# A change to a kernel

A Trainium2 kernel in Tile for eight cores. Each change is traced through the code before it is run; then its result is given, and at the end why.

## The inputs

From the reference program:

~~~python
D_MODEL = 2048
BATCH = 1
SEQ = 512
DEPTH = 1
GRID_W = 64
N_MIXERS = 2
N_NA_LAYERS = (DEPTH + N_MIXERS - 1) // N_MIXERS
N_MLA_LAYERS = DEPTH // N_MIXERS
RMS_EPS = 1e-6
NA_HEADS = 16
NA_HEAD_DIM = 128
NA_WIDTH = NA_HEADS * NA_HEAD_DIM
NA_KH_MAX = 8
NA_KW = 16
MLA_HEADS = 16
Q_LORA_RANK = 512
KV_LORA_RANK = 512
QK_NOPE_DIM = 128
QK_ROPE_DIM = 64
QK_HEAD_DIM = QK_NOPE_DIM + QK_ROPE_DIM
V_HEAD_DIM = 128
MLA_WIDTH = MLA_HEADS * V_HEAD_DIM
MLA_IN_DIM = Q_LORA_RANK + KV_LORA_RANK + QK_ROPE_DIM + MLA_WIDTH
ROPE_THETA = 10000.0
Q_BLOCK = 128
kernel_name = "hybrid_na_mla_sandwich_encoder"
_drawn_inputs = setup_float32
def setup_float32(seed: int = 0) -> dict:
    key = jax.random.key(0)
    ks = jax.random.split(key, 13)
    def w(k, shape, fan_in):
        return jax.random.normal(k, shape, jnp.float32) * fan_in ** -0.5
    def gain(k, shape):
        return 1.0 + 0.05 * jax.random.normal(k, shape, jnp.float32)
    return {
        "x": jax.random.normal(ks[0], (BATCH, SEQ, D_MODEL), jnp.float32),
        "norm_pre": gain(ks[1], (DEPTH, D_MODEL)),
        "norm_post": gain(ks[2], (DEPTH, D_MODEL)),
        "na_w_in": w(ks[3], (N_NA_LAYERS, D_MODEL, 4 * NA_WIDTH), D_MODEL),
        "na_rpb": 0.1 * jax.random.normal(ks[4], (N_NA_LAYERS, NA_HEADS, 2 * NA_KH_MAX - 1, 2 * NA_KW - 1), jnp.float32),
        "na_w_out": w(ks[5], (N_NA_LAYERS, NA_WIDTH, D_MODEL), NA_WIDTH),
        "mla_w_in": w(ks[6], (N_MLA_LAYERS, D_MODEL, MLA_IN_DIM), D_MODEL),
        "mla_q_norm": gain(ks[7], (N_MLA_LAYERS, Q_LORA_RANK)),
        "mla_w_q_b": w(ks[8], (N_MLA_LAYERS, Q_LORA_RANK, MLA_HEADS * QK_HEAD_DIM), Q_LORA_RANK),
        "mla_kv_norm": gain(ks[9], (N_MLA_LAYERS, KV_LORA_RANK)),
        "mla_w_kv_b": w(ks[10], (N_MLA_LAYERS, KV_LORA_RANK, MLA_HEADS * (QK_NOPE_DIM + V_HEAD_DIM)), KV_LORA_RANK),
        "mla_w_out": w(ks[11], (N_MLA_LAYERS, MLA_WIDTH, D_MODEL), MLA_WIDTH),
    }
def setup_float32(seed=0):
    import zlib
    import numpy as np
    out = dict(_drawn_inputs(seed))
    spreads = {}
    factors = {}
    for name, (base, spread) in spreads.items():
        noise = np.random.default_rng([zlib.crc32(name.encode()), seed]).standard_normal(out[name].shape)
        drawn = base * np.exp(spread * noise) if base else spread * noise
        out[name] = jnp.asarray(drawn.astype(out[name].dtype))
    for name, factor in factors.items():
        out[name] = (out[name] * factor).astype(out[name].dtype)
    return out
def setup_inputs():
    return {k: jnp.asarray(v).astype(jnp.bfloat16) for k, v in setup_float32(0).items()}
~~~

## The kernel

This version passes the check below.

~~~python
import ml_dtypes
import numpy as np
import concourse.bass as bass
from concourse import mybir
BF = mybir.dt.bfloat16
F32 = mybir.dt.float32
ACT = mybir.ActivationFunctionType
ALU = mybir.AluOpType
SHARD8 = ("core_a", "core_b", "hbm")
KT = 16
SCALE = 128 ** -0.5
def input_shard_spec():
    return {
        "na_rpb": (None, SHARD8, None, None),
        "na_w_out": (None, None, SHARD8),
        "norm_post": (None, SHARD8),
    }
def mask_table():
    m = np.zeros((2, 8, 8, 4, 8, 8), np.float32)
    for h in range(2):
        for i in range(8):
            for jm in range(4):
                for j in range(8):
                    d = jm * 8 + j - (h * 8 + i)
                    if not 0 <= d <= 15:
                        m[h, :, i, jm, :, j] = 1e30
    return m.reshape(128, 256)
def flip_table():
    f = np.zeros((64, 128), np.float32)
    for p in range(128):
        qr, i = p // 8 % 8, p % 8
        f[(7 - qr) * 8 + 7 - i, p] = -1.0
    return f
def kernel(tc, ins, outs):
    nc = tc.nc
    x, w, wo, out = ins["x"], ins["na_w_in"], ins["na_w_out"], outs[0]
    rb, gpre, gpost = ins["na_rpb"][0], ins["norm_pre"], ins["norm_post"]
    bf16 = ml_dtypes.bfloat16
    const_mask = nc.inline_tensor(mask_table().astype(bf16), name="const_mask")
    const_flip = nc.inline_tensor(flip_table().astype(bf16), name="const_flip")
    const_eye = nc.inline_tensor(np.eye(128).astype(bf16), name="const_eye")
    with tc.sbuf_pool(name="sb", bufs=1) as sb, tc.psum_pool(name="ps", bufs=1) as ps, tc.manual_schedule():
        def bank(name, dt=F32, shape=(128, 512), tag="acc"):
            return ps.tile(list(shape), dt, name=name, tag=tag, bufs=6 if tag == "acc" else 2)
        eye = sb.tile([128, 128], BF, name="eye")
        g16 = sb.tile([16, 128], BF, name="g16")
        nc.gpsimd.dma_start(out=g16[:], in_=gpre[0].rearrange("(j p) -> j p", p=128))
        nc.gpsimd.dma_start(out=eye[:], in_=const_eye[:])
        pids = {nc.scalar: nc.scalar.partition_id(), nc.gpsimd: nc.gpsimd.partition_id()}
        xT = [sb.tile([128, 4, 512], BF, name=f"xT{i}", tag="x", bufs=4) for i in range(4)]
        for k0, nk in ((0, 1), (1, 1), (2, 2), (4, 2), (6, 2), (8, 2), (10, 2), (12, 2), (14, 2)):
            nc.sync.dma_start_transpose(out=xT[k0 // 4][:, k0 % 4:k0 % 4 + nk], in_=x[0, :, k0 * 128:(k0 + nk) * 128])
        def w_load(s, ns, k0, nk, eng=nc.gpsimd):
            t = sb.tile([128, nk, ns, 256], BF, name=f"W{s}_{k0}")
            for i in range(ns):
                eng.dma_start(
                    out=t[:, :, i],
                    in_=w[0, k0 * 128:(k0 + nk) * 128, bass.ds(pids[eng] * 256 + (s + i) * 2048, 256)].rearrange("(b p) n -> p b n", p=128))
            for i in range(ns):
                W[s + i] += [t[:, b, i] for b in range(nk)]
        W = [[], [], [], []]
        for k0, nk in ((0, 1), (1, 1), (2, 2)):
            w_load(0, 2, k0, nk, nc.scalar)
        for k0, nk in ((4, 2), (6, 2), (8, 4), (12, 4)):
            w_load(0, 2, k0, nk)
        ones = sb.tile([128, 128], BF, name="ones")
        nc.vector.memset(ones[:], 1.0 / 2048.0)
        wsrc = sb.tile([128, 512], BF, name="wsrc")
        nc.vector.memset(wsrc[:], 0.0)
        eps = sb.tile([128, 1], F32, name="eps")
        nc.vector.memset(eps[:], 1e-6)
        nc.scalar.preload_act_table_set("natural_log_exp_and_others")
        warm = bank("warm", tag="s")
        for i in range(7):
            nc.tensor.matmul(warm[:], ones[:], wsrc[:], start=True, stop=True)
        gt_ps = bank("gtps", BF, (128, KT), "s")
        nc.tensor.transpose(gt_ps[:], g16[:], eye[0:16, 0:16])
        for i in range(2):
            nc.tensor.matmul(warm[:], ones[:], wsrc[:], start=True, stop=True)
        gT = sb.tile([128, KT], F32, name="gT")
        nc.vector.tensor_copy(gT[:], gt_ps[:])
        G = sb.tile([64, 713], BF, name="G")
        nc.sync.dma_start(out=G[:, 0:706], in_=bass.AP(rb.tensor, rb.offset, [[31, 8], [1, 8], [1, 706]]))
        flip = sb.tile([64, 128], BF, name="flip")
        nc.sync.dma_start(out=flip[:], in_=const_flip[:])
        mk = sb.tile([128, 256], BF, name="mk")
        nc.sync.dma_start(out=mk[:], in_=const_mask[:])
        hT = sb.tile([128, KT, 512], BF, name="hT")
        sq = sb.tile([128, KT, 512], BF, name="sq")
        s2 = sb.tile([128, 8, 512], BF, name="s2", tag="s2wo")
        s4 = sb.tile([128, 4, 512], BF, name="s4")
        nb = sb.tile([128, 2, 256], F32, name="nb")
        nbac = sb.tile([128, 2, 128], F32, name="nbac")
        qk_ps = [bank(f"qkps{i}") for i in range(4)]
        ss_ps = bank("ssps", tag="s")
        gps = bank("gps", F32, (128, 2, 192), "s")
        def qk_mm(k):
            for s in range(2):
                for hd in range(2):
                    nc.tensor.matmul(qk_ps[s * 2 + hd][:], W[s][k][:, hd * 128:(hd + 1) * 128], hT[:, k],
                                     start=(k == 0), stop=(k == KT - 1))
        for k in range(KT):
            perm = xT[k // 4][:, k % 4].rearrange("p (r m j) -> p m r j", r=8, m=8)
            nc.vector.tensor_scalar(hT[:, k].rearrange("p (m r j) -> p m r j", m=8, r=8), perm, gT[:, k:k + 1], None, ALU.mult)
            nc.scalar.activation(sq[:, k].rearrange("p (m r j) -> p m r j", m=8, r=8), perm, ACT.Square)
            if k < 12 and k % 2:
                i = k // 2
                nc.gpsimd.tensor_add(s2[:, i], sq[:, k - 1], sq[:, k])
                if i % 2:
                    nc.gpsimd.tensor_add(s4[:, i // 2], s2[:, i - 1], s2[:, i])
                    s, k0 = ((3, 0), (3, 8), (2, 0))[i // 2]
                    w_load(s, 1, k0, 8)
                    if i == 5:
                        w_load(2, 1, 8, 8)
            if k < KT - 1:
                qk_mm(k)
            if k == 13:
                nc.vector.tensor_add(s4[:, 3], s4[:, 0], s4[:, 1])
                nc.vector.tensor_add(s2[:, 6], sq[:, 12], sq[:, 13])
            if k == 14:
                nc.vector.tensor_add(s2[:, 7], s4[:, 3], s4[:, 2])
            if k == 12:
                for hd in range(2):
                    rhs = G[:, hd * 465:hd * 465 + 248].rearrange("p (k c) -> p k c", c=31)[:, :, 0:24]
                    nc.tensor.matmul(gps[:, hd], flip[:], rhs, start=True, stop=True)
        parts = [s2[:, 7], s2[:, 6], sq[:, 14], sq[:, 15]]
        for i, p in enumerate(parts):
            nc.tensor.matmul(ss_ps[:], ones[:], p, start=(i == 0), stop=(i == len(parts) - 1))
        qk_mm(KT - 1)
        for hd in range(2):
            for h in range(2):
                P = slice(h * 64, h * 64 + 64)
                gv = gps[P, hd].rearrange("p (k u j) -> p u k j", u=3, j=8)
                mv = mk[P, :].rearrange("p (u k j) -> p u k j", u=4, k=8)
                dst = nb[P, hd].rearrange("p (u k j) -> p u k j", u=4, k=8)
                nc.vector.tensor_add(dst[:, h:h + 3], mv[:, h:h + 3], gv)
                nc.vector.tensor_copy(dst[:, 3 - 3 * h], mv[:, 3 - 3 * h])
                u0 = 1 - h
                nc.vector.tensor_copy(nbac[P, hd].rearrange("p (u k j) -> p u k j", u=2, k=8), gv[:, u0:u0 + 2])
        R = sb.tile([128, 512], F32, name="R")
        lnr = sb.tile([128, 512], F32, name="lnr")
        nc.scalar.activation(lnr[:], ss_ps[:], ACT.Ln, bias=eps[:])
        nc.scalar.activation(R[:], lnr[:], ACT.Exp, scale=-0.5)
        nc.scalar.preload_act_table_set("exp_and_others")
        WO = sb.tile([128, KT, 256], BF, name="WO", tag="s2wo")
        nc.sync.dma_start(out=WO[:], in_=wo[0].rearrange("(b p) n -> p b n", p=128))
        gp = sb.tile([128, 256], BF, name="gp")
        nc.sync.dma_start(out=gp[:], in_=gpost[0:1, :].to_broadcast([128, 256]))
        xr = []
        for g in range(4):
            t = sb.tile([128, 2048], BF, name=f"xr{g}", tag="x", bufs=4)
            xv = x[0].rearrange("(r g h j) n -> g h r j n", r=8, g=4, h=2)
            for h in range(2):
                nc.sync.dma_start(out=t[h * 64:(h + 1) * 64], in_=xv[g, h])
            xr.append(t)
        qT, kT = [], []
        for hd in range(2):
            t = sb.tile([128, 512], BF, name=f"qT{hd}")
            nc.vector.scalar_tensor_tensor(t[:], qk_ps[hd][:], -SCALE, R[:], ALU.mult, ALU.mult)
            qT.append(t)
            t = sb.tile([128, 512], BF, name=f"kT{hd}")
            nc.vector.tensor_mul(t[:], qk_ps[2 + hd][:], R[:])
            kT.append(t)
        rp = sb.tile([128, 4], F32, name="rp")
        junk = sb.tile([128, 128], F32, name="junk")
        zps = [bank(f"zp{hd}") for hd in range(2)]
        zr = sb.tile([128, 2, 512], BF, name="zr")
        th = sb.tile([128, 2, 512], BF, name="th")
        u = sb.tile([128, 2, 512], BF, name="u")
        def z_mm(hd):
            for k in range(KT):
                nc.tensor.matmul(zps[hd][:], W[3][k][:, hd * 128:(hd + 1) * 128], hT[:, k], start=(k == 0), stop=(k == KT - 1))
        rs = sb.tile([128, 8], F32, name="rs")
        mn = sb.tile([128, 8], F32, name="mn")
        rc = sb.tile([128, 8], F32, name="rc")
        S, E, P, PT = [], {}, {}, []
        def s_mm(hd, b, sp):
            if b < 3:
                q0 = 64 + 128 * b
                nc.tensor.matmul(sp[:, b % 2], qT[hd][:, q0:q0 + 128], kT[hd][:, 128 * b:128 * b + 256], start=True, stop=True)
            else:
                nc.tensor.matmul(sp[0:64, 1, 0:128], qT[hd][:, 0:64], kT[hd][:, 0:128], start=True, stop=True)
                nc.tensor.matmul(sp[64:128, 1, 0:128], qT[hd][:, 448:512], kT[hd][:, 384:512], start=True, stop=True)
        def soft_a(c):
            hd, b = divmod(c, 4)
            n, bias = (256, nb[:, hd]) if b < 3 else (128, nbac[:, hd])
            t = sb.tile([128, n], F32, name=f"tn{c}")
            nc.vector.tensor_tensor_reduce(t[:], bias, S[c // 2][:, b % 2, 0:n], 1.0, 3e38, ALU.add, ALU.min, mn[:, c:c + 1])
            p = sb.tile([128, n], BF, name=f"p{c}")
            nc.scalar.activation(p[:], t[:], ACT.Exp, bias=mn[:, c:c + 1], scale=-1.0, accum_out=rs[:, c:c + 1])
            E[c] = p
        def soft_b(c):
            nc.vector.reciprocal(rc[:, c:c + 1], rs[:, c:c + 1])
            nc.vector.tensor_scalar(E[c][:], E[c][:], rc[:, c:c + 1], None, ALU.mult)
            P[divmod(c, 4)] = E[c]
        def pt_mm(hd):
            pt_ps = bank("ptps", BF, (128, 8, 128))
            for b in range(3):
                for a in range(2):
                    nc.tensor.transpose(pt_ps[:, b * 2 + a], P[hd, b][:, a * 128:(a + 1) * 128], eye[:])
            nc.tensor.transpose(pt_ps[:, 6], P[hd, 3][:], eye[:])
            pt = sb.tile([128, 7, 128], BF, name=f"pt{hd}")
            nc.scalar.copy(pt[:], pt_ps[:, 0:7])
            PT.append(pt)
        def gate(hd):
            nc.scalar.activation(th[:, hd], zr[:, hd], ACT.Tanh, scale=0.5)
            nc.vector.scalar_tensor_tensor(u[:, hd], th[:, hd], 1.0, zr[:, hd], ALU.add, ALU.mult)
        z_mm(0)
        for hd in range(2):
            for pair in range(2):
                S.append(bank(f"sp{hd}{pair}", F32, (128, 2, 256), "acc" if hd else "s"))
                for b in (2 * pair, 2 * pair + 1):
                    s_mm(hd, b, S[-1])
        z_mm(1)
        for g in range(4):
            nc.vector.tensor_tensor_reduce(junk[:], R[:, g * 128:(g + 1) * 128], eye[:], 1.0, 0.0, ALU.mult, ALU.add, rp[:, g:g + 1])
        for c in range(10):
            if c < 8:
                soft_a(c)
            if c == 5:
                nc.vector.tensor_mul(zr[:, 0], zps[0][:], R[:])
            if c >= 2:
                soft_b(c - 2)
        nc.vector.tensor_mul(zr[:, 1], zps[1][:], R[:])
        gate(0)
        v = sb.tile([128, 4, 256], BF, name="v")
        GT = [sb.tile([128, 8, 256], BF, name=f"GT{g}") for g in range(4)]
        Y = [sb.tile([128, 8, 136], F32, name=f"Y{g}") for g in range(4)]
        vps = {}
        def v_mm(g, k0, k1):
            if k0 == 0:
                vps[g] = bank(f"vp{g}")
            for k in range(k0, k1):
                nc.tensor.matmul(vps[g][:, 0:256], hT[:, k, g * 128:(g + 1) * 128], W[2][k], start=(k == 0), stop=(k == KT - 1))
            if k1 == KT:
                nc.scalar.mul(v[:, g], vps[g][:, 0:256], rp[:, g:g + 1])
        def o_piece(cc, g):
            op = bank("op", F32, (128, 2, 128), "s")
            for hd in range(2):
                hs = slice(hd * 128, hd * 128 + 128)
                lo, hi = op[:, hd, 0:64], op[:, hd, 64:128]
                if g == 0:
                    nc.tensor.matmul(lo, v[:, 0, hs], PT[hd][:, 6, 0:64], start=True, stop=True)
                else:
                    nc.tensor.matmul(lo, v[:, g - 1, hs], PT[hd][:, 2 * g - 2, 64:128], start=True, stop=False)
                    nc.tensor.matmul(lo, v[:, g, hs], PT[hd][:, 2 * g - 1, 64:128], start=False, stop=True)
                if g == 3:
                    nc.tensor.matmul(hi, v[:, 3, hs], PT[hd][:, 6, 64:128], start=True, stop=True)
                else:
                    nc.tensor.matmul(hi, v[:, g, hs], PT[hd][:, 2 * g, 0:64], start=True, stop=False)
                    nc.tensor.matmul(hi, v[:, g + 1, hs], PT[hd][:, 2 * g + 1, 0:64], start=False, stop=True)
            gt = sb.tile([128, 2, 128], BF, name=f"gt{g}")
            nc.vector.scalar_tensor_tensor(gt[:], op[:], 0.5, u[:, :, g * 128:(g + 1) * 128], ALU.mult, ALU.mult)
            return cc.remote_dma_broadcast_einops(
                GT[g][:], gt[:].rearrange("p a b -> p (a b)"), remote_sem=cc.sems[g], repeat="R p f -> S p R f")
        with tc.collective(replica_groups=[list(range(8))], shared_outs=[t[:] for t in GT + Y], sems=8) as cc:
            yps = {}
            yst = [sb.tile([128, 136], F32, name=f"ys{g}") for g in range(4)]
            for t in yst:
                nc.vector.memset(t[:, 128:136], 0.0)
            def y_mm(g, hds):
                if 0 in hds:
                    yps[g] = bank(f"yp{g}")
                for hd in hds:
                    for r in range(8):
                        nc.tensor.matmul(yps[g][:, 0:256], GT[g][:, r, hd * 128:(hd + 1) * 128], WO[:, 2 * r + hd],
                                         start=(hd == 0 and r == 0), stop=(hd == 1 and r == 7))
            def y_send(g):
                ys = yst[g]
                sqj = sb.tile([128, 256], F32, name="sqj", tag="sqj", bufs=2)
                nc.scalar.activation(sqj[:], yps[g][:, 0:256], ACT.Square, accum_out=ys[:, 128:129])
                nc.vector.tensor_mul(ys[:, 0:128].bitcast(BF), yps[g][:, 0:256], gp[:])
                return cc.remote_dma_broadcast_einops(Y[g][:], ys[:], remote_sem=cc.sems[4 + g], repeat="R p f -> S p R f")
            st = sb.tile([128, 4, 3], F32, name="st")
            ov = out[0].rearrange("(r g h j) n -> g h r j n", r=8, g=4, h=2)
            def final(g):
                nc.vector.reduce_sum(st[:, g, 0:1], Y[g][:, :, 128:129].rearrange("p a b -> p (a b)"), axis=mybir.AxisListType.X)
                nc.scalar.activation(st[:, g, 1:2], st[:, g, 0:1], ACT.Sqrt, bias=eps[:], scale=1.0 / 2048.0)
                nc.vector.reciprocal(st[:, g, 2:3], st[:, g, 1:2])
                rstd = st[:, g, 2:3]
                o = sb.tile([128, 8, 256], BF, name=f"o{g}")
                yv = Y[g][:, :, 0:128].bitcast(BF)
                xg = xr[g][:].rearrange("p (a b) -> p a b", a=8)
                nc.scalar.mul(o[:, 4:8], yv[:, 4:8], rstd)
                nc.vector.tensor_scalar(o[:, 0:4], yv[:, 0:4], rstd, None, ALU.mult)
                nc.vector.tensor_add(o[:, 0:4], o[:, 0:4], xg[:, 0:4])
                nc.gpsimd.tensor_add(o[:, 6:8], o[:, 6:8], xg[:, 6:8])
                nc.vector.tensor_add(o[:, 4:6], o[:, 4:6], xg[:, 4:6])
                for h in range(2):
                    nc.sync.dma_start(out=ov[g, h], in_=o[h * 64:(h + 1) * 64].rearrange("p a b -> p (a b)"))
            pt_mm(0)
            v_mm(0, 0, 16)
            gate(1)
            pt_mm(1)
            v_mm(1, 0, 16)
            v_mm(2, 0, 8)
            i0 = o_piece(cc, 0)
            v_mm(2, 8, 16)
            v_mm(3, 0, 8)
            i1 = o_piece(cc, 1)
            v_mm(3, 8, 16)
            nc.scalar.preload_act_table_set("sqrt_and_others")
            cc.wait_inc(cc.sems[0], i0, acquire=[GT[0][:]])
            y_mm(0, (0,))
            i2 = o_piece(cc, 2)
            i3 = o_piece(cc, 3)
            y_mm(0, (1,))
            cc.wait_inc(cc.sems[1], i1, acquire=[GT[1][:]])
            j0 = y_send(0)
            y_mm(1, (0, 1))
            cc.wait_inc(cc.sems[2], i2, acquire=[GT[2][:]])
            j1 = y_send(1)
            y_mm(2, (0, 1))
            cc.wait_inc(cc.sems[3], i3, acquire=[GT[3][:]])
            j2 = y_send(2)
            y_mm(3, (0, 1))
            j3 = y_send(3)
            cc.wait_inc(cc.sems[4], j0, acquire=[Y[0][:]])
            final(0)
            cc.wait_inc(cc.sems[5], j1, acquire=[Y[1][:]])
            final(1)
            cc.wait_inc(cc.sems[6], j2, acquire=[Y[2][:]])
            final(2)
            cc.wait_inc(cc.sems[7], j3, acquire=[Y[3][:]])
            final(3)
~~~

## The check

Each version is built for the chip and then run in the instruction-level simulator with its race detector on. The run must end, and the outputs must be finite and agree with the reference within bounds. A version can fail by a data race, a semaphore race, a deadlock, NaN or inf, wrong values, a read of memory that it has not written, or a refusal by the build. The simulator fills memory that was never written with NaN and refuses most reads of bytes that still belong to an earlier tile. Tile gives a tile its slot at its first write; tiles of one tag take their slots in the order in which the code first writes them, while other ready work may be reordered; a deadlock over slots is found when the kernel is built. The race detector takes semaphore waits and drains, with what follows from them, as order. Queue order serves between TensorE's matmuls and transposes, except in the row-tile case below; on another engine it does not order a compute instruction's write after an earlier compute instruction's read, whatever the distance. It also counts as data races, when nothing orders them, two engines on one PSUM bank and 32-partition quadrant, reads included; two matmuls from different row tiles of one tiling mode into one bank and quadrant; and two Pool instructions in which different Q7 cores both read or both write the same 16 partitions, the cores being counted from each operand's start partition. A wait on an engine's compute instruction covers its earlier compute instructions. Most reads of SBUF or PSUM bytes last written under another tensor's name are refused, padding included.

## Change 1, to the kernel above

~~~diff
--- before.py
+++ after.py
@@ -2,6 +2,7 @@
 import numpy as np
 import concourse.bass as bass
 from concourse import mybir
+from concourse.libnrt import PhysicalAddress, get_dma_mask_from_physical, logical_to_physical_core_id
 BF = mybir.dt.bfloat16
 F32 = mybir.dt.float32
 ACT = mybir.ActivationFunctionType
@@ -52,17 +53,21 @@
             nc.sync.dma_start_transpose(out=xT[k0 // 4][:, k0 % 4:k0 % 4 + nk], in_=x[0, :, k0 * 128:(k0 + nk) * 128])
         def w_load(s, ns, k0, nk, eng=nc.gpsimd):
             t = sb.tile([128, nk, ns, 256], BF, name=f"W{s}_{k0}")
-            for i in range(ns):
+            if ns == 2 and eng is nc.gpsimd:
+                eng.dma_start(
+                    out=t[:, 0],
+                    in_=w[0, k0 * 128:(k0 + nk) * 128, bass.ds(pids[eng] * 256, 4096)].rearrange(
+                        "p (s n) -> p s n", s=2)[:, :, 0:256])
+            for i in range(ns if ns == 1 or eng is nc.scalar else 0):
                 eng.dma_start(
                     out=t[:, :, i],
                     in_=w[0, k0 * 128:(k0 + nk) * 128, bass.ds(pids[eng] * 256 + (s + i) * 2048, 256)].rearrange("(b p) n -> p b n", p=128))
             for i in range(ns):
                 W[s + i] += [t[:, b, i] for b in range(nk)]
         W = [[], [], [], []]
-        for k0, nk in ((0, 1), (1, 1), (2, 2)):
-            w_load(0, 2, k0, nk, nc.scalar)
-        for k0, nk in ((4, 2), (6, 2), (8, 4), (12, 4)):
-            w_load(0, 2, k0, nk)
+        w_load(0, 2, 0, 1, nc.scalar)
+        for k in range(1, KT):
+            w_load(0, 2, k, 1)
         ones = sb.tile([128, 128], BF, name="ones")
         nc.vector.memset(ones[:], 1.0 / 2048.0)
         wsrc = sb.tile([128, 512], BF, name="wsrc")
@@ -270,7 +275,14 @@
                 sqj = sb.tile([128, 256], F32, name="sqj", tag="sqj", bufs=2)
                 nc.scalar.activation(sqj[:], yps[g][:, 0:256], ACT.Square, accum_out=ys[:, 128:129])
                 nc.vector.tensor_mul(ys[:, 0:128].bitcast(BF), yps[g][:, 0:256], gp[:])
-                return cc.remote_dma_broadcast_einops(Y[g][:], ys[:], remote_sem=cc.sems[4 + g], repeat="R p f -> S p R f")
+                for arm in tc.SwitchCoreId([mybir.EngineType.Pool]):
+                    rank = arm.logical % 8
+                    dst = PhysicalAddress.from_phys(logical_to_physical_core_id(arm.logical - rank, arm.node_id_4))
+                    engines = [e for e in range(16) if get_dma_mask_from_physical(arm.pa.phys, dst.phys) >> e & 1]
+                    cc.remote_dma(Y[g][:, rank], ys[:], remote_sem=cc.sems[4 + g], pid=dst.pnc, routing_id=dst.rid,
+                                  dma_engine_mask=sum(1 << e for e in engines[:8]))
+                    if rank == 0:
+                        cc.wait_inc(cc.sems[4 + g], 64, acquire=[Y[g][:]])
             st = sb.tile([128, 4, 3], F32, name="st")
             ov = out[0].rearrange("(r g h j) n -> g h r j n", r=8, g=4, h=2)
             def final(g):
@@ -306,20 +318,16 @@
             i3 = o_piece(cc, 3)
             y_mm(0, (1,))
             cc.wait_inc(cc.sems[1], i1, acquire=[GT[1][:]])
-            j0 = y_send(0)
+            y_send(0)
             y_mm(1, (0, 1))
             cc.wait_inc(cc.sems[2], i2, acquire=[GT[2][:]])
-            j1 = y_send(1)
+            y_send(1)
             y_mm(2, (0, 1))
             cc.wait_inc(cc.sems[3], i3, acquire=[GT[3][:]])
-            j2 = y_send(2)
+            y_send(2)
             y_mm(3, (0, 1))
-            j3 = y_send(3)
-            cc.wait_inc(cc.sems[4], j0, acquire=[Y[0][:]])
+            y_send(3)
             final(0)
-            cc.wait_inc(cc.sems[5], j1, acquire=[Y[1][:]])
             final(1)
-            cc.wait_inc(cc.sems[6], j2, acquire=[Y[2][:]])
             final(2)
-            cc.wait_inc(cc.sems[7], j3, acquire=[Y[3][:]])
             final(3)
~~~

### Trace

1. The hunks in order.
   - Import: three address helpers from `concourse.libnrt`.
   - `w_load`: with `ns == 2` on gpsimd, one DMA fills `t[:, 0]`. The per-`i` loop remains for `ns == 1` or the scalar queue.
   - Load list: sixteen W0 tiles with `nk` = 1, the first on scalar and fifteen on gpsimd. It was seven tiles.
   - `y_send`: the broadcast of `ys` into `Y[g]` becomes a per-core switch on Pool. It holds a `cc.remote_dma` into `Y[g][:, rank]` of one destination core, and a wait on `cc.sems[4 + g]` for 64 under `rank == 0`.
   - Tail: the names `j0`..`j3` and the four waits on sems 4 to 7 are removed; `final(0)`..`final(3)` remain.

2. Weight load, shapes. For `w_load(0, 2, 1, 1)` the tile is `[128, 1, 2, 256]`, so `t[:, 0]` is `[128, 2, 256]`. The source takes 128 rows and 4096 columns from `pid * 256`. It splits as `s=2`, n = 2048, and `[:, :, 0:256]` leaves `[128, 2, 256]`. The two parts start at `pid*256` and `pid*256 + 2048`, the columns the old loop read for `s + i` = 0 and 1. At pid 7 the slice ends at 1792 + 4096 = 5888, inside 8192. The values are the same.

3. Is every W entry still made once and in order? The first call appends k = 0 to `W[0]` and `W[1]`. The trips k = 1, 8 and 15 append one entry each, and `range(1, KT)` gives fifteen, so both lists reach 16. In those calls `range(ns if ns == 1 or eng is nc.scalar else 0)` is empty, so nothing is written twice. The later calls `w_load(s, 1, k0, 8)` have `ns` 1, so the loop runs once and the new branch is skipped. Names are `W0_0`..`W0_15`, `W3_0`, `W3_8`, `W2_0`, `W2_8`, all different. Bytes per partition stay at 16 × 1024 for W0/W1. Plain DMAs from GpSimd are allowed; the Trainium skill's DMA page ties only transposes to the hardware generators. This place closes.

4. Destination of the new send. `rank = arm.logical % 8` and the destination is `arm.logical - rank`. For logical 0 it is core 0; for 3 it is 3 − 3 = 0; for 7 it is 7 − 7 = 0. All eight cores therefore send to core 0, each into its own column: `Y[g][:, 0]`, `Y[g][:, 3]`, `Y[g][:, 7]`. Each slice is `[128, 136]` F32, the shape of `ys`. The writes are disjoint, and core 0's eight columns are all covered, its own included.

5. Can the wait of 64 on core 0 pass early? `engines[:8]` keeps at most eight engines per sender. If the mask offers eight and each posts one increment, eight senders give 8 × 8 = 64 only once everything has landed. The lines of `remote_dma` that set its increment are not printed, nor is the mask function, so the exact count is not settled here. The constant is consistent with the mask length. Sems 4 to 7 are one per `g`, so no other send raises the same one.

6. Can core 0's Pool wait close a cycle? `y_send(0)` on core 0 blocks Pool until all cores have sent g = 0. Each sender needs `yps[0]`, hence `GT[0]` from every core's `i0`. `o_piece` 0 to 3 are all written before `y_send(0)`, so core 0's pieces are already on their way when its Pool blocks. The waits on sems 1, 2 and 3 need only `i1`, `i2`, `i3`, sent before any blocking. For g = 3 the senders depend on the same pieces. Cores 1 to 7 have no such wait, so they never depend on core 0's sem 4. No cycle appears.

7. The removed waits, one by one. Four waits acquired `Y[0]`..`Y[3]` on every core just before `final(g)`. Their replacement sits inside `if rank == 0`, so core 0 has an acquire of `Y[g]` before `final(g)`. On cores 1 to 7 there is none. Does anything else order or fill `Y[g]` there?

8. Writers of `Y[g]` on core 3, by search. `Y = [sb.tile([128, 8, 136], F32, ...)` allocates without filling. The memsets in the collective touch `yst`: `nc.vector.memset(t[:, 128:136], 0.0)`, a different tensor. Core 3's own `remote_dma` goes to core 0. No core's destination is 3, as step 4 found. The old broadcast `repeat="R p f -> S p R f"` was what filled all eight copies, and it is gone. So on core 3, as on 1, 2 and 4 to 7, no printed line ever writes `Y[g]`.

9. Readers of those bytes. Is `final(g)` restricted to core 0? The tail calls `final(0)` at the outer level, after the switch has ended, so every core executes it. Its first line is `nc.vector.reduce_sum(st[:, g, 0:1], Y[g][:, :, 128:129]...)`. On core 3 that reads eight never-written floats per partition. Next `yv = Y[g][:, :, 0:128].bitcast(BF)` is read by `nc.scalar.mul` and `tensor_scalar`. The fill is NaN, so the sum, `rstd` and then `o` become NaN, and `o` is stored to that core's `ov`.

10. Could listing Y in `shared_outs` count as a write? That argument, `[t[:] for t in GT + Y]`, exposes the tiles to remote senders; nothing printed there supplies data. It does not help cores 1 to 7. Whether the check looks at their outputs is not printed, but the unwritten read happens before any comparison.

11. Remaining places. The source `ys` is complete before the send if the builder tracks the reads of `cc.remote_dma`: `activation` writes column 128, the memset wrote 128..135, `tensor_mul` writes 0..127. So padding is written under `ys`. The `xr`, `gp` and `WO` reads are unchanged. The send's eight 544-byte-row transfers touch no PSUM.

12. Weighing. The weight loads close by the column arithmetic of step 2, and core 0's path is sound if the count is 64. The certain fault is on the seven other cores: `final(0)` reads `Y[0]`, which nothing there has written. This is met at the first `reduce_sum` on every schedule, and NaN in the output is only its consequence. The forecast is a failure by a read of never-written memory. The remaining room for a pass is that only core 0 might be judged.

Verdict before the run: it reads memory that it has not written, or goes out of bounds (chance of passing: 25 in 100).

### Result

The version read memory that it had not written, or went out of bounds.

~~~text
concourse.bass_interp.WorkerFailure: Worker process crashed during simulation: 2 (exit code 1), 3 (exit code 1), 4 (exit code 1), 5 (exit code 1), 6 (exit code 1), 8 (exit code 1)
Worker 2 raised RuntimeError: Attempt to read data for sbuf tensor Y0_475 (id: 86) accessed memory that's uninitialized
(The other workers' errors are in this exception's `raised`, and on stderr.)
~~~

## Trying a fix

Steps 8 and 9 found this. Tensor Y0_475 is `Y[0]`, first read by `final(0)`; workers 2 to 6 and 8 likely are ranks other than 0. Line `dst = ...arm.logical - rank` leaves them unfilled. Every rank needs all eight slices and the acquire of 64.

~~~diff
--- before.py
+++ after.py
@@ -278,10 +278,10 @@
                 for arm in tc.SwitchCoreId([mybir.EngineType.Pool]):
                     rank = arm.logical % 8
-                    dst = PhysicalAddress.from_phys(logical_to_physical_core_id(arm.logical - rank, arm.node_id_4))
-                    engines = [e for e in range(16) if get_dma_mask_from_physical(arm.pa.phys, dst.phys) >> e & 1]
-                    cc.remote_dma(Y[g][:, rank], ys[:], remote_sem=cc.sems[4 + g], pid=dst.pnc, routing_id=dst.rid,
-                                  dma_engine_mask=sum(1 << e for e in engines[:8]))
-                    if rank == 0:
-                        cc.wait_inc(cc.sems[4 + g], 64, acquire=[Y[g][:]])
+                    for peer in range(8):
+                        dst = PhysicalAddress.from_phys(logical_to_physical_core_id(arm.logical - rank + peer, arm.node_id_4))
+                        engines = [e for e in range(16) if get_dma_mask_from_physical(arm.pa.phys, dst.phys) >> e & 1]
+                        cc.remote_dma(Y[g][:, rank], ys[:], remote_sem=cc.sems[4 + g], pid=dst.pnc, routing_id=dst.rid,
+                                      dma_engine_mask=sum(1 << e for e in engines[:8]))
+                    cc.wait_inc(cc.sems[4 + g], 64, acquire=[Y[g][:]])
             st = sb.tile([128, 4, 3], F32, name="st")
             ov = out[0].rearrange("(r g h j) n -> g h r j n", r=8, g=4, h=2)
~~~

Each core now pushes its slice to all eight, so every `Y[g]` has columns 0 to 7 written, for all four g, and every arm acquires it before `final(g)`. The tiles and their space are unchanged. The new risk is the count: 64 needs eight engines for each of eight senders at every destination, and the mask function is not printed. Eight sends per arm might also meet a limit of the builder. A pass is more likely than not. Chance of passing: 72 in 100.

The patched version passed the check.

The pass bears out missing data as the cause: the message names six workers, and the code leaves all seven other cores unfilled. It also bears out 64 as the count at every receiver in the simulator; no run was made on a chip. The patch cures the fault, giving up the change's single destination: each core now sends eight times per `g`. Only the slices were missing: after the join the reads of `Y[g]` on every rank already waited for 64. Announcing it in every arm replaces the padding, which would have added to the real increments. That the failing workers are ranks other than 0 was a likely guess.

## Why change 1 failed

The rule is the check's: most reads of bytes never written are refused, those of `Y[g]` in `final(g)` here among them. Before the change, `cc.remote_dma_broadcast_einops(Y[g][:], ys[:], ...)` filled every core's copy of `Y[g]`, and that protected the reads in `final(g)`, which stands outside the switch. A wait cannot stand in for the data: `cc.wait_inc` here only declares a count, and the join pads the other arms up to it.

On a chip (not run) the seven other cores would store values made from leftover bytes, core 0 untouched.

The trace in hindsight. The forecast was right, by the right cause. Steps 4, 8 and 9 decided it. Step 6 is false in "`y_send(0)` on core 0 blocks Pool until all cores have sent g = 0": `cc.wait_inc` there executes nothing and holds no engine; the absence of a cycle stands. Step 7 is false in "On cores 1 to 7 there is none": a dependent after the join waits for the largest count over the arms, 64, with the others padded up to it, though no data arrives. Step 6's "Cores 1 to 7 have no such wait" falls with it, though none of them depends on core 0's semaphore. Step 9's NaN in `o` never arose, since the read itself was refused. Step 5 rested on unprinted increments; the patched version passes with 64 at every receiver, which bears the count out in the simulator. Step 12's doubt, whether only core 0 is judged, did not matter to the failure.

To carry over. When a broadcast becomes a send to one core, check each core that still reads the buffer for a writer, local or remote; a declared count or its padding at a join writes no bytes.
